# A change to a kernel

A Trainium2 kernel in raw Bass. Each change is traced through the code before it is run; then its result is given, and at the end why.

## The inputs

From the reference program:

~~~python
D_MODEL = 1024
BATCH = 1
SEQ = 512
DEPTH = 1
DEC_BATCH = 8
DEC_SEQ = 8
PAST_LEN = 4096
PAGE_SIZE = 128
BRANCH_W = 512
CHUNK = 128
GM_GROUPS = 8
GM_HD = BRANCH_W // GM_GROUPS
RW_HEADS = 8
RW_HD = BRANCH_W // RW_HEADS
RW_W_LORA = 64
RW_A_LORA = 64
RW_G_LORA = 128
RW_COLS = 3 * BRANCH_W + RW_W_LORA + RW_A_LORA + RW_G_LORA
XA_HEADS = 4
XA_HD = BRANCH_W // XA_HEADS
N_MEM = 256
N_BRANCH = 3
IN_COLS = 2 * BRANCH_W + RW_COLS + BRANCH_W + N_BRANCH * D_MODEL
IN_SPLITS = (BRANCH_W, 2 * BRANCH_W, 2 * BRANCH_W + RW_COLS, 3 * BRANCH_W + RW_COLS)
RW_SPLITS = (BRANCH_W, 2 * BRANCH_W, 3 * BRANCH_W, 3 * BRANCH_W + RW_W_LORA,
             3 * BRANCH_W + RW_W_LORA + RW_A_LORA)
N_GROUPS = 4
EXP_PER_GROUP = 8
EXP_TOPK = 2
EXP_FF = 512
RMS_EPS = 1e-6
LN_EPS = 1e-5
GN_EPS = 64e-5
kernel_name = "hybrid_gmlp_rwkv7_memxattn_hiermoe_step"
~~~

The reference program's inputs, by name, type and shape:

~~~text
x_prompt: float32 [1, 512, 1024]
x_sample: float32 [8, 8, 1024]
state_rwkv_S: float32 [1, 8, 8, 64, 64]
state_rwkv_shift: float32 [1, 8, 1792]
cache_mem_k: float32 [1, 8, 256, 4, 128]
cache_mem_v: float32 [1, 8, 256, 4, 128]
mem_prompt: float32 [1, 256, 1024]
norm1_g: float32 [1, 1024]
w_in: float32 [1, 1024, 6400]
gate_b: float32 [1, 3072]
gm_ln_g: float32 [1, 512]
gm_ln_b: float32 [1, 512]
gm_ws: float32 [1, 8, 128, 128]
gm_bs: float32 [1, 8, 128]
rw_mu: float32 [1, 1792]
rw_w0: float32 [1, 512]
rw_w2: float32 [1, 64, 512]
rw_a0: float32 [1, 512]
rw_a2: float32 [1, 64, 512]
rw_g2: float32 [1, 128, 512]
rw_k_k: float32 [1, 512]
rw_k_a: float32 [1, 512]
rw_r_k: float32 [1, 8, 64]
rw_lnx_g: float32 [1, 512]
rw_lnx_b: float32 [1, 512]
xa_wk: float32 [1, 1024, 512]
xa_wv: float32 [1, 1024, 512]
w_branch: float32 [1, 3, 512, 1024]
w_out: float32 [1, 1024, 1024]
norm2_g: float32 [1, 1024]
rg_w: float32 [1, 1024, 4]
rg_b: float32 [1, 4]
re_w: float32 [1, 4, 1024, 8]
re_b: float32 [1, 4, 8]
e_wg: float32 [1, 4, 8, 1024, 512]
e_wu: float32 [1, 4, 8, 1024, 512]
e_wd: float32 [1, 4, 8, 512, 1024]
final_g: float32 [1024]
~~~

## The kernel

This version passes the check below. Parts that the changes do not touch are left out, as marked.

~~~python
from contextlib import ExitStack
import concourse.bass as bass
import concourse.mybir as mybir
import numpy as np
from concourse.alu_op_type import AluOpType as ALU
ACT = mybir.ActivationFunctionType
AX = mybir.AxisListType
F32 = mybir.dt.float32
F32R = mybir.dt.float32r
I32 = mybir.dt.int32
U32 = mybir.dt.uint32
D = 1024
KD = D // 128
SEQ = 512
DB, DS = 8, 8
NS = DB * DS
NT = SEQ + NS
W = 512
NB = W // 128
TILES = [(128 * t, 128) for t in range(SEQ // 128)] + [(SEQ, NS)]
C = 64
NC = SEQ // C
RW = 3 * W + 256
RB = RW // 128
HD = 64
CH = 128
GG = 8
NM = 256
XH = 4
# ... lines 30 to 50 left out
    def done(self, instruction, name):
        assert self.names[self.next % len(self.names)] == name, (self.names[self.next % len(self.names)], name)
        self.next += 1
        instruction.then_inc(self.sem, 1)
    def wait(self, engine, name, i=0):
        value = i * len(self.names) + (self.ahead * len(self.names) + self.at[name])
        if isinstance(i, int):
            engine.wait_ge(self.sem, value)
        else:
            await_round(engine, self.sem, value)
# ... lines 61 to 64 left out
        self.engine, self.sem, self.base, self.n = engine, sem, 0, 0
# ... lines 66 to 76 left out
def unit_plan():
    chunks, units = [], []
    def add(kind, src, width, parts, tiles=KD):
        chunks.append((kind, src, width, tiles))
        step = width // parts
        for p in range(parts):
            n = sum(u[0] == kind for u in units)
            units.append((kind, n, len(chunks) - 1, p * step, (p + 1) * step, tiles))
# ... lines 85 to 92 left out
    for dp in range(D // 256):
        for b in range(3):
            add("merge", ("merge", (b, dp)), 256, 2, KD + NB)
    for c in range(D // W):
        add("out", ("out", c * W), W, 2)
    return chunks, units
def build(nc, x_prompt, x_sample, state_rwkv_S, state_rwkv_shift, cache_mem_k, cache_mem_v, mem_prompt,
# ... lines 100 to 104 left out
    ctx = ExitStack()
    with ctx:
# ... lines 107 to 109 left out
            cursor[0] += (nbytes + 63) // 64 * 64
            assert cursor[0] <= 229368, cursor[0]
            return at
        def sb(name, shape, dtype=F32, at=None):
            n = 4
            for s in shape[1:]:
                n *= s
# ... lines 117 to 123 stand in the diff
        before = sb("before", [128, 128])
        same_head = sb("same_head", [128, 128])
        low_s = sb("low_s", [128, 2, 64])
        up_s = sb("up_s", [128, 2, 64])
        up_i = sb("up_i", [128, 2, 64])
        own = sb("own", [128, DB])
        restart = sb("restart", [128, NT])
        par = sb("par", [128, P_END])
        bs_t = sb("bs_t", [128, GG])
        bs_s = sb("bs_s", [NS, GG])
        ssq = sb("ssq", [128, 8])
        rstd = sb("rstd", [128, 8])
        xnh_at = place(4 * KD * NT)
        xnl_at = place(4 * KD * NT)
        xnh = sb("xnh", [128, KD, NT], F32R, xnh_at)
        xnl = sb("xnl", [128, KD, NT], F32R, xnl_at)
# ... lines 140 to 151 left out
        rows = sb("rows", [P_GB + 24, 128], F32, z3 + 28672)
        okr = sb("bsn", [GG, 128], F32, z3 + 29184)
        pt = sb("pt", [128, RB, 585], F32, z + 18432)
# ... lines 155 to 209 left out
        wsn = sb("wsn", [NS, GG, NS], F32, z3 + 28672)
        wst = sb("wst", [NS, GG, NS], F32, z3 + 30720)
# ... lines 212 to 215 left out
        qt = sb("qt", [128, XH, NT], F32, z3)
        mn = sb("mn", [128, 2, D], F32, z3 + 9216)
        qm = sb("qm", [128, XH, NT], F32, z3 + 9216)
        mth = sb("mth", [128, KD, NM], F32R, z3 + 18432)
        mtl = sb("mtl", [128, KD, NM], F32R, z3 + 26624)
# ... lines 221 to 228 left out
        oh = sb("oh", [128, 3 * NB, NT], F32R, z3)
        ol = sb("ol", [128, 3 * NB, NT], F32R, z3 + 27648)
        mt = sb("mt", [128, KD, NT], F32, z)
        gate = [sb(f"gate{n}", [128, NT], F32, z + 18432 + 2304 * n) for n in range(2)]
        prod = sb("prod", [128, NT], F32, z + 18432 + 4608)
        assert z3 + 55296 <= 229368
        mh = sb("mh", [128, KD, NT], F32R, xnh_at)
        ml = sb("ml", [128, KD, NT], F32R, xnl_at)
# ... lines 237 to 241 left out
        xt2 = sb("xt2", [128, KD, NT], F32, z)
        g2b = sb("g2b", [128, D], F32, z + 18432)
        wr = sb("wr", [128, KD, NG + EX], F32, z + 22528)
# ... lines 245 to 279 left out
        xs = [sb("xs0", [128, KD, 2 * CAP], F32R, xnh_at + 32768), sb("xs1", [128, KD, 2 * CAP], F32R, z3 + 36864)]
# ... lines 281 to 299 left out
        xs32 = sb("xs32", [128, KD, CAP], F32, z3 + 36864)
# ... lines 301 to 306 left out
        chunks, units = unit_plan()
        RWKV_UNITS = 7
        kinds = [u[0] for u in units]
        first_unit = {k: kinds.index(k) for k in kinds}
# ... lines 311 to 319 left out
        hi_ready, lo_ready, unit_used = sem("hi_ready"), sem("lo_ready"), sem("unit_used")
        blocks_done = sem("blocks_done")
        state_ready = sem("state_ready")
        act_evac = Steps(sem("act_evac"), [u for u, k in enumerate(kinds) if k != "wv" and k != "out"])
        dve_evac = Steps(sem("dve_evac"), [u for u, k in enumerate(kinds) if k not in ("u", "v", "wk")])
# ... lines 325 to 331 left out
        act_r = Steps(sem("act_r"), [("row", n) for n in range(4)] + [("pt", b) for b in range(RB)] + ["tanh", "ad", "gd"]
                      + [(w, b) for b in range(NB) for w in ("z", "a")] + [("sq", b) for b in range(NB)] + ["root"]
                      + [(w, b) for b in range(NB) for w in ("e1", "e2", "e3")])
        dve_r = Steps(sem("dve_r"), ["prev"] + [("mixed", b) for b in range(RB)]
# ... lines 336 to 366 left out
        act_m = Steps(sem("act_m"), [("oh", n) for n in range(3)] + ["mh0", "mh1"])
        dve_m = Steps(sem("dve_m"), [("ol", n) for n in range(3)] + ["ml0", "ml1"])
# ... lines 369 to 392 left out
        def moe_sp(sp):
# ... lines 394 to 408 left out
            sp.wait_ge(hi_ready, len(units))
            sp.wait_ge(lo_ready, len(units))
            first(0, 0, 0)
            first(0, 1, 1)
            sp.wait_ge(unit_used, len(units))
# ... lines 414 to 444 left out
            sp.dma_start(y_sample.rearrange("b t d -> (b t) d"), h[0:NS, 4, :]).then_inc(stored, 16)
            sp.wait_ge(stored, 16 * (6 + NB + 5))
        def moe_pe(pe):
            dve_evac.wait(pe, len(units) - 1)
# ... lines 449 to 460 left out
            for t, (t0, tn) in enumerate(TILES):
                for k in range(KD):
                    mm = pe.matmul(psum[4][0:tn, 36 * t:36 * t + 36], xt2[:, k, t0:t0 + tn], wr[:, k, :],
                                   start=(k == 0), stop=(k == KD - 1))
# ... lines 465 to 475 left out
            with pe.Fori(0, ROUNDS) as i:
                for s in range(2):
                    await_round(pe, gathered[s], 16 * i + 16)
                    for k in range(KD):
# ... lines 480 to 483 left out
                    for q in range(4):
                        dve_e.wait(pe, ("lo", s, q), i)
                        for k in range(KD):
                            for part in (wh, wl):
                                mm = pe.matmul(psum[q // 2][:, 256 * (q % 2):256 * (q % 2) + 256], xs[s][:, k, :],
                                               part[:, q % 3, 256 * k:256 * k + 256],
                                               start=(k == 0 and part is wh), stop=(k == KD - 1 and part is wl))
# ... lines 491 to 504 left out
                    for q in (4, 5):
                        dve_e.wait(pe, ("lo", s, q), i)
                        for c in range(2):
                            for k in range(2):
                                for part in (wh, wl):
                                    mm = pe.matmul(psum[4 + c][:, :], hs[:, 2 * (q - 4) + k, :],
                                                   part[:, q % 3, 1024 * k + 512 * c:1024 * k + 512 * c + 512],
                                                   start=(q == 4 and k == 0 and part is wh), stop=(q == 5 and k == 1 and part is wl))
# ... lines 513 to 578 left out
        def e_part(part, q):
            return part[:, q % 3, :].rearrange("p (k n) -> p k n", n=256)
        def moe_dve(dve, seq):
            dve_evac.wait(dve, len(units) - 1)
# ... lines 583 to 605 left out
            seq(dve.tensor_tensor(lg[0:NS, 4, :], psum[4][0:NS, 4 * n36:5 * n36], rb[0:NS, :], ALU.add))
            dve_t.done(dve.tensor_copy(lg8[:, :, 0:NG], lg[:, :, 0:NG]), "lg")
            dve_t.wait(dve, "lg")
            def top(src, n):
                for t in range(5):
                    last = dve.max(mx[n][:, t, :], src[:, t, :])
                seq(last)
                for t in range(5):
                    last = dve.max_index(mi[n][:, t, :], mx[n][:, t, :], src[:, t, :])
                seq(last)
# ... lines 616 to 644 left out
            dve_t.done(dve.tensor_tensor(sel[0:NS, 4, :], oh12[0:NS, 0, 4, :], oh12[0:NS, 1, 4, :], ALU.add), "sel")
# ... lines 646 to 741 left out
                    pool_e.done(pool.tensor_copy(is_[:, s:s + 1], tab[:, :, :].rearrange("p j e -> p (j e)")[:, bass.ds(2 * i + s, 1)]), ("is", s))
# ... lines 743 to 765 left out
        def general_pe(pe):
            with pe.If(some_overflow(pe)):
                with pe.Fori(0, EX) as e:
                    with pe.Fori(0, MORE) as j:
                        r = MORE * e + j
                        await_round(pe, more_gathered, 16 * r + 16)
                        for k in range(KD):
# ... lines 773 to 776 left out
                        for n in range(2):
                            for k in range(KD):
                                mm = pe.matmul(psum[n][0:CAP, :], xs32[:, k, :], slots[n][:, FF * k:FF * k + FF],
                                               start=(k == 0), stop=(k == KD - 1))
# ... lines 781 to 829 left out
        block = ctx.enter_context(nc.Block())
        @block.sync
        def _(sp):
            def chunk(j):
                kind, (what, where), width, _ = chunks[j]
                if j >= 2:
                    last = max(n for n, u in enumerate(units) if u[2] == j - 2)
                    sp.wait_ge(hi_ready, last + 1)
                    sp.wait_ge(lo_ready, last + 1)
                slot = ring[:, j % 2, :]
                if what == "merge":
                    b, dp = where
                    c = COL_G + b * D + dp * 256
                    sp.dma_start(slot[:, 0:KD * 256].rearrange("p (k n) -> p k n", n=256),
                                 w_in_v[:, :, c:c + 256]).then_inc(slot_loaded[j % 2], 16)
                    sp.dma_start(slot[:, KD * 256:(KD + NB) * 256].rearrange("p (k n) -> p k n", n=256),
# ... lines 846 to 849 left out
                sp.dma_start(slot[:, 0:KD * width].rearrange("p (k n) -> p k n", n=width),
# ... lines 851 to 856 left out
            sp.dma_start(x_sb[0:NS, 4, :], x_sample.rearrange("b t d -> (b t) d")).then_inc(x_loaded, 16)
            sp.dma_start(g1b[:, :], norm1_g.to_broadcast([128, D])).then_inc(g1_loaded, 16)
            for at, src in ((P_MU, rw_mu), (P_W0, rw_w0), (P_A0, rw_a0), (P_KK, rw_k_k), (P_KA, rw_k_a),
                            (P_RK, rw_r_k.rearrange("a h n -> a (h n)")), (P_GB, gate_b)):
                v = src.rearrange("a (c p) -> (a c) p", p=128)
                sp.dma_start(rows[at:at + v.shape[0], :], v).then_inc(par_loaded, 16)
# ... lines 863 to 865 left out
            for b in range(DB):
                sp.dma_start(bs_s[DS * b:DS * b + DS, :], gm_bs[0, :, 0:DS].rearrange("g t -> t g"),
# ... lines 868 to 901 left out
            for b in range(DB):
                sp.dma_start(wsn[DS * b:DS * b + DS, :, DS * b:DS * b + DS],
                             gm_ws[0, :, 0:DS, 0:DS].rearrange("g t s -> t g s")).then_inc(diag_loaded, 16)
# ... lines 905 to 907 left out
            store(gmlp_v_out[0].rearrange("b t w -> (b t) w"), vg[0:NS, 4, :])
# ... lines 909 to 913 left out
            act_evac.wait(sp, first_unit["wk"] + 1)
            store(mem_k_out[0, 0].rearrange("(m p) h d -> p m (h d)", p=128), kn[:, :, :])
            chunk(9)
            dve_evac.wait(sp, first_unit["wv"] + 1)
            store(mem_v_out[0, 0].rearrange("(m p) h d -> p m (h d)", p=128), vn[:, :, :])
            for n in range(2 * DB):
                src = (cache_mem_k if n < DB else cache_mem_v)[0, n % DB].rearrange("(m p) h d -> p m (h d)", p=128)
                if n == 0:
                    sp.wait_ge(unit_used, first_unit["wv"] + 2)
# ... lines 923 to 930 left out
            sp.wait_ge(unit_used, first_unit["out"])
            for t in range(4):
                sp.dma_start(h[:, t, :], x_prompt[0, 128 * t:128 * t + 128, :]).then_inc(x2_loaded, 16)
            sp.dma_start(h[0:NS, 4, :], x_sample.rearrange("b t d -> (b t) d")).then_inc(x2_loaded, 16)
            moe_sp(sp)
        @block.tensor
# ... lines 937 to 951 stand in the diff
                                pe.matmul(part, w_h, xh_(k, cols), start=(k == 0), stop=False)
                                pe.matmul(part, w_h, xl_(k, cols), start=False, stop=False)
                                mm = pe.matmul(part, w_l, xh_(k, cols), start=False, stop=(k == nk - 1))
                        return mm
                    def xn_(t):
# ... lines 957 to 969 stand in the diff
                        out = banks[t // 2][0:tn, 256 * (t % 2):256 * (t % 2) + 256]
                        for k in range(KD):
                            w_h, w_l = whi[:, 256 * k:256 * k + 256], wlo[:, 256 * k:256 * k + 256]
                            pe.matmul(out, hi_[:, k, t0:t0 + tn], w_h, start=(k == 0), stop=False)
                            pe.matmul(out, lo_[:, k, t0:t0 + tn], w_h, start=False, stop=False)
                            mm = pe.matmul(out, hi_[:, k, t0:t0 + tn], w_l, start=False, stop=(k == KD - 1))
                else:
                    for m in range(2):
                        out = banks[0][:, 256 * m:256 * m + 256]
                        for k in range(KD):
# ... lines 980 to 982 left out
                            mm = pe.matmul(out, mth[:, k, 128 * m:128 * m + 128], w_l, start=False, stop=(k == KD - 1))
# ... lines 984 to 991 left out
            pe.transpose(psum[7][:, 0:npar], rows[0:npar, :], ident[0:npar, 0:npar])
# ... lines 993 to 999 left out
                    mm = pe.transpose(psum[n % 7][:, 128 * k:128 * k + tn],
                                      x_sb[0:tn, t, 512 * g + 128 * k:512 * g + 128 * k + 128], ident[0:tn, 0:tn])
                pe_n1.done(mm, ("turned", t, g))
            dve_n1.wait(pe, ("lo", 4, 1))
            act_n1.wait(pe, "bs")
            pe.wait_ge(rw_loaded, 16 * 8)
# ... lines 1006 to 1011 stand in the diff
            for n in range(4):
                for b in range(4 * n, min(4 * n + 4, RB)):
                    mm = pe.transpose(psum[n][0:9, 128 * (b % 4):128 * (b % 4) + 128], pt[:, b, 512:585:9], ident[:, :])
                pe_r.done(mm, f"shift_out{n}")
            act_r.wait(pe, "ad")
            act_r.wait(pe, ("row", 3))
            for b in range(NB):
                if b >= 2:
                    act_r.wait(pe, ("a", b - 2))
                for w, p in (("z", 0), ("a", 64)):
                    n = 4 + 2 * (b % 2) + p // 64
                    pe.matmul(psum[n][:, :], w2[p:p + 64, 128 * b:128 * b + 128], wa[p:p + 64, 0:SEQ], start=True, stop=True)
                    mm = pe.matmul(psum[n - 4][:, 0:NS], w2[p:p + 64, 128 * b:128 * b + 128], wa[p:p + 64, SEQ:NT],
# ... lines 1025 to 1027 left out
            for b in range(NB):
                act_r.wait(pe, ("sq", b))
                if b >= 2:
                    dve_r.wait(pe, ("cut", b - 2))
                n = 4 + 2 * (b % 2)
                pe.matmul(psum[n][:, :], same_head[:, :], o_gm[:, b, 0:SEQ], start=True, stop=True)
                mm = pe.matmul(psum[n + 1][:, 0:NS], same_head[:, :], o_gm[:, b, SEQ:NT], start=True, stop=True)
                pe_r.done(mm, ("heads", b))
            for b in range(NB):
                dve_r.wait(pe, ("rk", b))
# ... lines 1038 to 1042 left out
            dve_r.wait(pe, "bonus")
            def each_head():
                for b in range(NB):
                    for p in (0, 64):
                        yield b, slice(p, p + 64)
            def scores(pe_t, act_t, i, sample):
# ... lines 1049 to 1061 left out
                for src, bank, col in ((vc, 3, 0), (bc, 3, 256), (kc, 4, 0)):
                    for b, q in each_head():
                        pe.matmul(psum[bank][q, col + 64 * b:col + 64 * b + 64], src[q, b, :], i64[q, :], start=True, stop=True)
# ... lines 1065 to 1069 left out
                for n in levels:
# ... lines 1071 to 1073 left out
                    last = n == levels[-1]
                    for b, q in each_head():
                        if not last:
# ... lines 1077 to 1079 left out
                        elif last:
# ... lines 1081 to 1168 left out
            act_evac.wait(pe, first_unit["v"] + 1)
# ... lines 1170 to 1174 left out
            for g in range(GG):
                mm = pe.transpose(psum[2][0:NS, NS * g:NS * g + NS], wsn[:, g, :], ident[0:NS, 0:NS])
# ... lines 1177 to 1185 left out
            for t, (t0, tn) in enumerate(TILES):
                dve_g.wait(pe, ("o", t))
                if t >= 3:
                    act_g.wait(pe, ("o", t - 3))
                for b in range(NB):
                    mm = pe.transpose(psum[t % 3][:, 128 * b:128 * b + tn], ug[0:tn, t, 128 * b:128 * b + 128],
                                      ident[0:tn, 0:tn])
# ... lines 1193 to 1198 stand in the diff
                if n >= 2:
                    dve_x.wait(pe, ("lo", *MG[n - 2]))
                for k in range(4):
                    mm = pe.transpose(bank[:, 128 * k:128 * k + 128], mn[:, m, 512 * g + 128 * k:512 * g + 128 * k + 128],
                                      ident[:, :])
                pe_x.done(mm, ("mem", m, g))
            dve_x.wait(pe, ("lo", 1, 1))
            units_of("wk", "wv")
            act_evac.wait(pe, first_unit["wk"] + 1)
            dve_evac.wait(pe, first_unit["wv"] + 1)
# ... lines 1209 to 1213 left out
            def score(t, t0, tn):
                for x in range(XH):
                    mm = pe.matmul(psum[x // 2][0:tn, NM * (x % 2):NM * (x % 2) + NM], qt[:, x, t0:t0 + tn], ktm[:, x, :],
# ... lines 1217 to 1237 left out
            for b in range(DB):
# ... lines 1239 to 1249 left out
                for x in range(XH):
                    mm = pe.matmul(psum[x // 2][0:NS, NM * (x % 2):NM * (x % 2) + NM], qm[:, x, NS * b:NS * b + NS],
# ... lines 1252 to 1254 left out
            for n in range(8):
                mm = pe.transpose(psum[2][:, NS * n:NS * n + NS], prob[0:NS, n // 2, 128 * (n % 2):128 * (n % 2) + 128],
                                  ident[0:NS, 0:NS])
            pe_x.done(mm, "sturned")
            act_x.wait(pe, "sturned")
            for b in range(DB):
                pe.wait_ge(kv_loaded[b % 4], 16 * (b // 4 + 3))
                for x in range(XH):
                    for m in range(2):
                        mm = pe.matmul(psum[4][:, NS * x + DS * b:NS * x + DS * b + DS], kvs[:, b % 4, m, 128 * x:128 * x + 128],
                                       prt[:, 2 * x + m, DS * b:DS * b + DS], start=(m == 0), stop=(m == 1))
                pe_v.done(mm, ("v", b))
            act_x.wait(pe, "so")
            dve_m.wait(pe, ("ol", 2))
# ... lines 1269 to 1279 left out
        def unit_raw(u):
            _, _, j, c0, c1, tiles = units[u]
            width = chunks[j][2]
            return ring[:, j % 2, 0:tiles * width].rearrange("p (k n) -> p k n", n=width)[:, :, c0:c1]
        def unit_part(part, u):
            _, _, _, c0, c1, tiles = units[u]
            return part[:, u % 3, 0:tiles * (c1 - c0)].rearrange("p (k n) -> p k n", n=c1 - c0)
        def chunk_count(j):
            return sum(16 * (2 if chunks[n][0] == "merge" else 1) for n in range(j % 2, j + 1, 2))
        def heads3(ap):
            return ap.rearrange("p (h n) -> p h n", n=64)
        @block.scalar
        def _(act):
            seq = Sequence(act, act_seq)
            upto = split_plan()
            def split(u):
                j = units[u][2]
                act.wait_ge(slot_loaded[j % 2], chunk_count(j))
# ... lines 1298 to 1312 left out
            for n, (t, g) in enumerate(TG):
                t0, tn = TILES[t]
                pe_n1.wait(act, ("turned", t, g))
                act_n1.done(act.activation(xnh[:, 4 * g:4 * g + 4, t0:t0 + tn],
                                           psum[n % 7][:, :].rearrange("p (k n) -> p k n", n=128)[:, :, 0:tn],
                                           ACT.Copy), ("hi", t, g))
# ... lines 1319 to 1325 stand in the diff
                act_r.done(act.activation(sho[:, 512 * n:512 * n + w_], psum[n][0:9, 0:w_], ACT.Copy), ("row", n))
            for b in range(RB):
                dve_r.wait(act, ("mixed", b))
                act_r.done(act.activation(pt[:, b, 0:NT], mix[b % 2][:, :], ACT.Copy), ("pt", b))
            act_r.wait(act, ("pt", RB - 1))
            act_r.done(act.activation(wa[0:64, :], pt[0:64, 12, 0:NT], ACT.Tanh), "tanh")
            act_r.done(act.activation(wa[64:128, :], pt[64:128, 12, 0:NT], ACT.Copy), "ad")
            act_r.done(act.activation(pt[:, 13, 0:NT], pt[:, 13, 0:NT], ACT.Sigmoid), "gd")
            for b in range(NB):
                for w, p, dst, c in (("z", 0, sig, P_W0), ("a", 64, aa, P_A0)):
# ... lines 1336 to 1339 left out
                    act.activation(dst[:, b, 0:SEQ], psum[n][:, :], ACT.Sigmoid, bias=par[:, c + b:c + b + 1])
                    act_r.done(act.activation(dst[:, b, SEQ:NT], psum[n - 4][:, 0:NS], ACT.Sigmoid,
                                              bias=par[:, c + b:c + b + 1]), (w, b))
            for b in range(NB):
                dve_r.wait(act, ("kk", b))
                act_r.done(act.activation(o_gm[:, b, :], o_rw[:, b, :], ACT.Square), ("sq", b))
            dve_r.wait(act, ("cut", NB - 1))
            act_r.done(act.activation(o_gm[:, :, :], o_gm[:, :, :], ACT.Sqrt), "root")
            for b in range(NB):
                dve_r.wait(act, ("sum", b))
                if b >= 1:
                    dve_r.wait(act, ("done", b - 1))
                act_r.done(act.activation(e1[:, :], tmp1[:, :], ACT.Exp, scale=-DECAY), ("e1", b))
                dve_r.wait(act, ("less", b))
                act_r.done(act.activation(tmp2[:, :], tmp2[:, :], ACT.Exp, scale=-DECAY), ("e2", b))
                act_r.done(act.activation(tmp1[:, :], tmp1[:, :], ACT.Exp, scale=DECAY), ("e3", b))
            dve_r.wait(act, "bonus")
            dve_r.wait(act, ("done", NB - 1))
            def block_start(i, act_t, cols, rcols, sg):
                act.activation(ar[:, :, 0, :], o_rw[:, :, cols], ACT.Copy)
                act_t.done(act.activation(ar[:, :, 1, :], rcols, ACT.Copy), "ar")
                act.activation(bc[:, :, :], o_gm[:, :, cols], ACT.Copy)
# ... lines 1362 to 1371 left out
            with act.Fori(0, NC) as i:
                await_round(act, blocks_done, i + 1)
                block_start(i, act_b, bass.ds(i * C, C), pt[:, 0:NB, bass.ds(i * C, C)], pt[:, 13, bass.ds(i * C, C)])
# ... lines 1375 to 1392 left out
            block_start(0, act_s, slice(SEQ, NT), pt[:, 0:NB, SEQ:NT], pt[:, 13, SEQ:NT])
# ... lines 1394 to 1404 left out
            act_s.done(act.activation(o_rw[:, :, SEQ:NT], heads3(psum[7][:, 256:512]), ACT.Copy), "out")
            for u in range(first_unit["u"], first_unit["v"] + 2):
                upto(u + 3, split)
                act.wait_ge(unit_used, u + 1)
                if u == first_unit["u"]:
                    act.wait_ge(stored, 16 * (3 + NB))
# ... lines 1411 to 1419 stand in the diff
                act_g.done(act.activation(wt[:, 4 * n:4 * n + 4, :], psum[n][:, :].rearrange("p (g n) -> p g n", n=128),
                                          ACT.Copy), f"w{n}")
            pe_g.wait(act, "ws")
            act_g.done(act.activation(wst[:, :, :], psum[2][0:NS, :].rearrange("p (g n) -> p g n", n=NS), ACT.Copy), "ws")
            dve_g.wait(act, "var")
            act_g.done(act.activation(mv[:, :, 1], mv[:, :, 1], ACT.Sqrt), "root")
            for t, (t0, tn) in enumerate(TILES):
                pe_g.wait(act, ("turned", t))
                act_g.done(act.activation(o_gm[:, :, t0:t0 + tn],
                                          psum[t % 3][:, :].rearrange("p (b n) -> p b n", n=128)[:, :, 0:tn], ACT.Copy), ("o", t))
            for u in range(first_unit["q"], first_unit["q"] + 2):
# ... lines 1431 to 1437 stand in the diff
                                          psum[6 + n % 2][:, :].rearrange("p (k n) -> p k n", n=128), ACT.Copy), ("hi", m, g))
            for u in range(first_unit["wk"], first_unit["wv"] + 2):
                upto(min(u + 3, len(units)), split)
# ... lines 1441 to 1447 stand in the diff
                                          psum[6 + m][:, :].rearrange("p (x n) -> p x n", n=128), ACT.Copy), f"kt{m}")
            def exps(name, tn):
                dve_x.wait(act, ("max", name) if name is not None else "smax")
                for x in range(XH):
                    e = act.activation(prob[0:tn, x, :], psum[x // 2][0:tn, NM * (x % 2):NM * (x % 2) + NM], ACT.Exp,
                                       bias=smx[0:tn, 1, x:x + 1], scale=128 ** -0.5, accum_out=smx[0:tn, 2, x:x + 1])
# ... lines 1454 to 1466 left out
            exps(None, NS)
            pe_x.wait(act, "sturned")
            act_x.done(act.activation(prt[:, :, 0:NS], psum[2][:, :].rearrange("p (n t) -> p n t", t=NS), ACT.Copy), "sturned")
            pe_v.wait(act, ("v", DB - 1))
            act_x.done(act.activation(o_xa[:, :, SEQ:NT], psum[4][:, 0:XH * NS].rearrange("p (x t) -> p x t", t=NS),
                                      ACT.Copy), "so")
            act_x.wait(act, "so")
            for n, o in enumerate((o_gm, o_rw, o_xa)):
                act_m.done(act.activation(oh[:, NB * n:NB * n + NB, :], o[:, :, :], ACT.Copy), ("oh", n))
            for u in range(first_unit["merge"], first_unit["out"]):
                upto(min(u + 3, len(units)), split)
                act.wait_ge(unit_used, u + 1)
                n = units[u][1]
                b, d = (n // 2) % 3, 2 * (n // 6) + n % 2
# ... lines 1481 to 1488 stand in the diff
                act_m.done(act.activation(mh[:, 4 * n:4 * n + 4, :], mt[:, 4 * n:4 * n + 4, :], ACT.Copy), f"mh{n}")
            for u in range(first_unit["out"], len(units)):
                upto(min(u + 3, len(units)), split)
            moe_act(act, seq)
        @block.vector
        def _(dve):
# ... lines 1495 to 1509 left out
                                                     ALU.mult, ALU.mult), ("xn", t))
            act_n1.wait(dve, "par")
            dve_n1.done(dve.tensor_scalar(par[:, P_OK:P_END], par[:, P_KA:P_KA + 4], -1.0, 1.0, ALU.mult, ALU.add), "ok")
            for n, (t, g) in enumerate(TG):
                t0, tn = TILES[t]
                act_n1.wait(dve, ("hi", t, g))
                dve_n1.done(dve.tensor_tensor(xnl[:, 4 * g:4 * g + 4, t0:t0 + tn],
                                              psum[n % 7][:, :].rearrange("p (k n) -> p k n", n=128)[:, :, 0:tn],
                                              xnh[:, 4 * g:4 * g + 4, t0:t0 + tn].bitcast(F32), ALU.subtract), ("lo", t, g))
            samples = lambda b: pt[:, b, SEQ + 1:585].rearrange("p (s t) -> p s t", t=DS + 1)
            dve_n1.wait(dve, ("lo", 4, 1))
            seq(dve.memset(pt[:, :, 0:1], 0.0))
            pe_r.wait(dve, "shift_in")
            for b in range(RB):
                last = dve.tensor_copy(samples(b)[:, :, 0], psum[6][:, DB * b:DB * b + DB])
            dve_r.done(last, "prev")
# ... lines 1526 to 1536 stand in the diff
            pe_r.wait(dve, "shift_out3")
            act_evac.wait(dve, RWKV_UNITS - 1)
            for b in range(RB):
                m = mix[b % 2]
                if b >= 2:
                    act_r.wait(dve, ("pt", b - 2))
                m_s = m[:, SEQ:NT].rearrange("p (s t) -> p s t", t=DS)
                dve.tensor_tensor(m[:, 0:SEQ], pt[:, b, 0:SEQ], pt[:, b, 1:SEQ + 1], ALU.subtract)
                seq(dve.tensor_tensor(m_s, samples(b)[:, :, 0:DS], samples(b)[:, :, 1:DS + 1], ALU.subtract))
                mu = par[:, P_MU + b:P_MU + b + 1]
                dve.scalar_tensor_tensor(m[:, 0:SEQ], m[:, 0:SEQ], mu, pt[:, b, 1:SEQ + 1], ALU.mult, ALU.add)
                dve_r.done(dve.scalar_tensor_tensor(m_s, m_s, mu, samples(b)[:, :, 1:DS + 1], ALU.mult, ALU.add), ("mixed", b))
            for b in range(NB):
                act_r.wait(dve, ("pt", NB + b))
                dve_r.done(dve.tensor_scalar(o_rw[:, b, :], pt[:, NB + b, 0:NT], par[:, P_KK + b:P_KK + b + 1], None, ALU.mult),
                           ("kk", b))
            for b in range(NB):
                pe_r.wait(dve, ("heads", b))
                n = 4 + 2 * (b % 2)
                dve.tensor_scalar(o_gm[:, b, 0:SEQ], psum[n][:, :], 1e-24, None, ALU.max)
                dve_r.done(dve.tensor_scalar(o_gm[:, b, SEQ:NT], psum[n + 1][:, 0:NS], 1e-24, None, ALU.max), ("cut", b))
            act_r.wait(dve, "root")
            seq(dve.reciprocal(o_gm[:, :, :], o_gm[:, :, :]))
            dve_r.done(dve.tensor_tensor(o_rw[:, :, :], o_rw[:, :, :], o_gm[:, :, :], ALU.mult), "unit")
            dve_r.wait(dve, "unit")
            for b in range(NB):
                r_, k_ = pt[:, b, 0:NT], pt[:, NB + b, 0:NT]
                if b >= 1:
                    dve_r.wait(dve, ("done", b - 1))
                dve_r.done(dve.tensor_tensor_scan(tmp1[:, :], restart[:, :], sig[:, b, :], 0.0, ALU.mult, ALU.add), ("sum", b))
                dve_r.wait(dve, ("sum", b))
                dve_r.done(dve.tensor_tensor(tmp2[:, :], tmp1[:, :], sig[:, b, :], ALU.subtract), ("less", b))
                dve_r.wait(dve, ("less", b))
# ... lines 1570 to 1572 left out
                dve_r.done(dve.scalar_tensor_tensor(sig[:, b, :], r_, par[:, P_RK + b:P_RK + b + 1], k_, ALU.mult, ALU.mult),
# ... lines 1574 to 1576 left out
                dve_r.wait(dve, ("rk", b))
                dve.tensor_copy(wcp[:, b, :], e1[:, C - 1:SEQ:C])
                dve.tensor_copy(wcs[:, b, :], e1[:, SEQ + DS - 1:NT:DS])
# ... lines 1580 to 1582 left out
                dve_r.done(dve.scalar_tensor_tensor(o_rw[:, b, :], o_rw[:, b, :], -1.0, tmp2[:, :], ALU.mult, ALU.mult),
                           ("done", b))
            dve_r.wait(dve, ("done", NB - 1))
            pe_r.wait(dve, ("bonus", NB - 1))
            dve_r.done(dve.tensor_copy(bon[:, :, :], psum[0][:, 0:NB * (NC + 1)].rearrange("p (c b) -> p c b", b=NB)), "bonus")
            dve_r.wait(dve, "bonus")
# ... lines 1589 to 1594 left out
            def masks(i, pe_t, dve_t, levels, m):
# ... lines 1596 to 1606 left out
                for n in levels:
                    pe_t.wait(dve, ("level", n), i)
                    lv = psum[0][:, :].rearrange("p (b x n) -> p b x n", x=2, n=C)
                    if n != levels[-1]:
                        last = dve.tensor_copy(ptt[:, :, 0, :], lv[:, :, 0, :])
                    if n > 0:
                        dve_t.wait(dve, ("level", n - 1), i)
                        last = dve.tensor_tensor(ptt[:, :, 1, :], ptt[:, :, 1, :], lv[:, :, 1, :], ALU.add)
                    dve_t.done(last, ("level", n))
# ... lines 1616 to 1629 left out
            with dve.Fori(0, NC) as i:
                seq.enter(i, 10)
                await_round(dve, blocks_done, i + 1)
                dve.tensor_copy(kc[:, :, :], pt[:, NB:2 * NB, bass.ds(i * C, C)])
                dve_b.done(dve.tensor_copy(vc[:, :, :], pt[:, 2 * NB:3 * NB, bass.ds(i * C, C)]), "copied")
# ... lines 1635 to 1647 left out
            dve.tensor_copy(kc[:, :, :], pt[:, NB:2 * NB, SEQ:NT])
            dve_s.done(dve.tensor_copy(vc[:, :, :], pt[:, 2 * NB:3 * NB, SEQ:NT]), "copied")
# ... lines 1650 to 1653 left out
            def keep_own(name, dst):
                for b in range(NB):
                    pe_s.wait(dve, (name, b))
                    seq(dve.tensor_tensor(big[b][:, :, :], heads3(psum[1 + b][:, :]), own_, ALU.mult))
                    dve_s.done(dve.tensor_reduce(dst[:, b, :], big[b][:, :, :].rearrange("p s i -> p i s"), AX.X, ALU.add),
# ... lines 1659 to 1666 left out
            for b in range(NB):
                if b >= 2:
                    pe_s.wait(dve, ("sn", b - 2))
                for n, src in enumerate((ut, vt)):
                    last = dve.tensor_tensor(big[2 * (b % 2) + n][:, :, :], src[:, b, :].unsqueeze(1).to_broadcast([128, DB, HD]),
                                             own_, ALU.mult)
                dve_s.done(last, ("spread", b))
# ... lines 1674 to 1686 left out
            for u in range(first_unit["u"], first_unit["v"] + 2):
                upto(u + 3, split)
                dve.wait_ge(unit_used, u + 1)
            act_evac.wait(dve, first_unit["v"] + 1)
# ... lines 1691 to 1703 left out
            for t, (_, tn) in enumerate(TILES):
                pe_g.wait(dve, ("s", t))
                if t >= 1:
                    dve_g.wait(dve, ("o", t - 1))
                bias = (bs_s if t == 4 else bs_t)[0:tn, :].unsqueeze(2).to_broadcast([tn, GG, HD])
                seq(dve.tensor_tensor(heads3(gtmp[0:tn, :]), heads3(psum[3 + t][0:tn, :]), bias, ALU.add))
                dve_g.done(dve.tensor_tensor(ug[0:tn, t, :], ug[0:tn, t, :], gtmp[0:tn, :], ALU.mult), ("o", t))
            for u in range(first_unit["q"], first_unit["q"] + 2):
                upto(u + 3, split)
                dve.wait_ge(unit_used, u + 1)
# ... lines 1714 to 1723 stand in the diff
                dve_x.done(dve.tensor_tensor(mtl[cut], psum[6 + n % 2][:, :].rearrange("p (k n) -> p k n", n=128),
                                             mth[cut].bitcast(F32), ALU.subtract), ("lo", m, g))
            for u in range(first_unit["wk"], first_unit["wv"] + 2):
                upto(min(u + 3, len(units)), split)
# ... lines 1728 to 1734 stand in the diff
                                             psum[g][0:tn, :].rearrange("p (x n) -> p x n", n=NM), AX.X, ALU.max)
                seq(last)
                dve_x.done(dve.tensor_scalar(smx[0:tn, 1, :], smx[0:tn, 0, :], -(128 ** -0.5), None, ALU.mult), name)
            def normalise(tn, name):
                seq(dve.reciprocal(smx[0:tn, 3, :], smx[0:tn, 2, :]))
                dve_x.done(dve.tensor_tensor(prob[0:tn, :, :], prob[0:tn, :, :],
                                             smx[0:tn, 3, :].unsqueeze(2).to_broadcast([tn, XH, NM]), ALU.mult), name)
# ... lines 1742 to 1749 left out
            for x in range(XH):
                last = dve.tensor_copy(qm[:, x, :].rearrange("p (b n) -> p b n", n=NS + DS)[:, :, 0:DS],
                                       qt[:, x, SEQ:NT].rearrange("p (b n) -> p b n", n=DS))
            dve_x.done(last, "qm")
# ... lines 1754 to 1757 left out
            maxima(NS, "smax")
            act_x.wait(dve, "sp")
            normalise(NS, "sp")
            dve_x.done(dve.tensor_copy(smx[0:NS, 0, :], smx[0:NS, 1, :]), "sturned")
            for n, o in enumerate((o_gm, o_rw, o_xa)):
                act_m.wait(dve, ("oh", n))
                dve_m.done(dve.tensor_tensor(ol[:, NB * n:NB * n + NB, :], o[:, :, :], oh[:, NB * n:NB * n + NB, :].bitcast(F32),
                                             ALU.subtract), ("ol", n))
# ... lines 1766 to 1780 stand in the diff
                dve_evac.done(last, u)
            for n in range(2):
                act_m.wait(dve, f"mh{n}")
                dve_m.done(dve.tensor_tensor(ml[:, 4 * n:4 * n + 4, :], mt[:, 4 * n:4 * n + 4, :],
                                             mh[:, 4 * n:4 * n + 4, :].bitcast(F32), ALU.subtract), f"ml{n}")
            for u in range(first_unit["out"], len(units)):
                upto(min(u + 3, len(units)), split)
# ... lines 1788 to 1794 stand in the diff
                hv = h[0:NS, 4, c0:c0 + 256]
                dve_evac.done(dve.tensor_tensor(hv, hv, banks[2][0:NS, 0:256], ALU.add), u)
            moe_dve(dve, seq)
        @block.gpsimd
        def _(pool):
            seq = Sequence(pool, pool_seq)
# ... lines 1801 to 1815 left out
            for p in (0, 64):
                select(own[p:p + 64, :], [[-DS, DB]], 0, 1, ALU.is_ge, 0.0)
                select(own[p:p + 64, :], [[DS, DB]], DS - 1, -1, ALU.is_ge, 0.0)
            for m, sign, op in ((low_s, 1, ALU.is_gt), (up_s, -1, ALU.is_gt), (up_i, -1, ALU.is_ge)):
# ... lines 1820 to 1822 left out
                seq(pool.tensor_tensor(m[:, 1, :].rearrange("p (b s) -> p b s", s=DS), m[:, 0, :].rearrange("p (b s) -> p b s", s=DS),
                                       own[:, :].unsqueeze(2).to_broadcast([128, DB, DS]), ALU.mult))
            seq(pool.memset(restart[:, :], 1.0))
            seq(pool.memset(restart[:, 0:SEQ:C], 0.0))
            pool.memset(restart[:, SEQ:NT:DS], 0.0).then_inc(consts_ready, 1)
            def bonus(src):
                return pool.tensor_tensor(bv[:, :, :], vt[:, :, :], src.unsqueeze(2).to_broadcast([128, NB, C]), ALU.mult)
            dve_r.wait(pool, "bonus")
# ... lines 1831 to 1842 left out
            pool_g.done(pool.affine_select(out=wsn[:, :, :], in_=wsn[:, :, :], compare_op=ALU.is_ge, fill=0.0, base=0,
                                           pattern=[[0, GG], [-1, NS]], channel_multiplier=1), "causal")
# ... lines 1845 to 1849 left out
_OUTS = [(1, SEQ, D), (DB, DS, D), (1, 1, 2 * NB, HD, HD), (1, 1, RW), (1, 1, NM, XH, 128), (1, 1, NM, XH, 128),
         (1, DB, 2 * NB, HD, HD), (1, DB, RW), (1, DB, DS, W)]
# ... lines 1852 to 1867 left out
~~~

## The check

Each version is built for the chip and then run in the instruction-level simulator with its race detector on. The run must end, and the outputs must be finite and agree with the reference within bounds. A version can fail by a data race, a semaphore race, a deadlock, NaN or inf, wrong values, a read of memory that it has not written, or a refusal by the build. The simulator fills memory that was never written with NaN and refuses most reads of bytes that still belong to an earlier tile.

## Change 1, to the kernel above

~~~diff
--- before.py
+++ after.py
@@ -117,7 +117,16 @@
             return nc.alloc_sbuf_tensor_at(name, shape, dtype, offset=place(n) if at is None else at)
         def sem(name):
             return ctx.enter_context(nc.semaphore(name))
-        psum = [ctx.enter_context(nc.psum_tensor(f"bank{b}", [128, 512], F32)) for b in range(8)]
+        banks8 = ctx.enter_context(nc.psum_tensor("bank", [128, 8, 512], F32))
+        psum = [banks8[:, b, :] for b in range(8)]
+        def pair(u, m):
+            return banks8[:, 4 * (u % 2) + 2 * m:4 * (u % 2) + 2 * m + 2, :]
+        def prompt_of(u, m):
+            return pair(u, m)[:, :, 0:256]
+        def sample_of(u, m):
+            return pair(u, m)[:, 1, 256:256 + NS]
+        def two(ap):
+            return ap.rearrange("p (a n) -> p a n", a=2)
         ident = sb("ident", [128, 128])
         i64 = sb("i64", [128, 64])
         ones = sb("ones", [128, 128])
@@ -937,15 +946,15 @@
         def _(pe):
             def unit(u):
                 kind, n, _, c0, c1, tiles = units[u]
-                banks = psum[3 * (u % 2):3 * (u % 2) + 3]
+                banks = psum[4 * (u % 2):4 * (u % 2) + 4]
                 whi, wlo = (t[:, u % 3, :] for t in (wh, wl))
                 pe.wait_ge(lo_ready, u + 1)
                 for e in (act_evac, dve_evac):
                     if u >= 2 and u - 2 in e.at:
                         e.wait(pe, u - 2)
                 if kind in ("rwkv", "q", "merge"):
-                    def rows(tile0, wcols, nk, xh_, xl_, out512, out64):
-                        for part, cols in ((out512, slice(0, SEQ)), (out64, slice(SEQ, NT))):
+                    def rows(tile0, wcols, nk, xh_, xl_, m):
+                        for part, cols in ((pair(u, m)[:, 0, 0:256], slice(0, 256)), (pair(u, m)[:, 1, 0:320], slice(256, NT))):
                             for k in range(nk):
                                 w_h = whi[:, (tile0 + k) * (c1 - c0) + wcols:(tile0 + k) * (c1 - c0) + wcols + 128]
                                 w_l = wlo[:, (tile0 + k) * (c1 - c0) + wcols:(tile0 + k) * (c1 - c0) + wcols + 128]
@@ -957,13 +966,11 @@
                         return lambda k, cols: t[:, k, cols]
                     if kind == "merge":
                         b = (n // 2) % 3
-                        rows(0, 0, KD, xn_(xnh), xn_(xnl), banks[0][:, :], banks[2][:, 0:NS])
-                        mm = rows(KD, 0, NB, lambda k, c: oh[:, NB * b + k, c], lambda k, c: ol[:, NB * b + k, c],
-                                  banks[1][:, :], banks[2][:, NS:2 * NS])
+                        rows(0, 0, KD, xn_(xnh), xn_(xnl), 0)
+                        mm = rows(KD, 0, NB, lambda k, c: oh[:, NB * b + k, c], lambda k, c: ol[:, NB * b + k, c], 1)
                     else:
                         for m in range(2):
-                            mm = rows(0, 128 * m, KD, xn_(xnh), xn_(xnl), banks[m][:, :],
-                                      banks[2][:, NS * m:NS * m + NS])
+                            mm = rows(0, 128 * m, KD, xn_(xnh), xn_(xnl), m)
                 elif kind in ("u", "v", "out"):
                     hi_, lo_ = (mh, ml) if kind == "out" else (xnh, xnl)
                     for t, (t0, tn) in enumerate(TILES):
@@ -1006,6 +1013,7 @@
             for b in range(RB):
                 mm = pe.transpose(psum[6][:, DB * b:DB * b + DB], shn[:, 128 * b:128 * b + 128], ident[0:DB, 0:DB])
             pe_r.done(mm, "shift_in")
+            dve_r.wait(pe, "prev")
             units_of("rwkv")
             act_evac.wait(pe, RWKV_UNITS - 1)
             dve_evac.wait(pe, RWKV_UNITS - 1)
@@ -1193,6 +1201,8 @@
                 pe_g.done(mm, ("turned", t))
             act_g.wait(pe, ("o", 4))
             units_of("q")
+            act_evac.wait(pe, first_unit["q"] + 1)
+            dve_evac.wait(pe, first_unit["q"] + 1)
             pe.wait_ge(mem_loaded, 32)
             for n, (m, g) in enumerate(MG):
                 bank = psum[6 + n % 2]
@@ -1319,7 +1329,7 @@
             for u in range(RWKV_UNITS):
                 upto(min(u + 3, RWKV_UNITS), split)
                 act.wait_ge(unit_used, u + 1)
-                act_evac.done(act.activation(pt[:, 2 * u, 1:SEQ + 1], psum[3 * (u % 2)][:, :], ACT.Copy), u)
+                act_evac.done(act.activation(two(pt[:, 2 * u, 1:SEQ + 1]), prompt_of(u, 0), ACT.Copy), u)
             for n in range(4):
                 pe_r.wait(act, f"shift_out{n}")
                 w_ = min(512, RW - 512 * n)
@@ -1411,9 +1421,9 @@
                 _, n, _, c0, c1, _ = units[u]
                 dst = ug if kinds[u] == "u" else vg
                 for m in range(2):
-                    act.activation(dst[:, 2 * m:2 * m + 2, c0:c1], psum[3 * (u % 2) + m][:, :].rearrange("p (t n) -> p t n", n=256),
+                    act.activation(dst[:, 2 * m:2 * m + 2, c0:c1], psum[4 * (u % 2) + m][:, :].rearrange("p (t n) -> p t n", n=256),
                                    ACT.Gelu_apprx_tanh)
-                act_evac.done(act.activation(dst[0:NS, 4, c0:c1], psum[3 * (u % 2) + 2][0:NS, 0:256],
+                act_evac.done(act.activation(dst[0:NS, 4, c0:c1], psum[4 * (u % 2) + 2][0:NS, 0:256],
                                              ACT.Gelu_apprx_tanh), u)
             for n in range(2):
                 pe_g.wait(act, f"w{n}")
@@ -1431,7 +1441,7 @@
                 upto(u + 3, split)
                 act.wait_ge(unit_used, u + 1)
                 n = units[u][1]
-                act_evac.done(act.activation(qt[:, 2 * n, 0:SEQ], psum[3 * (u % 2)][:, :], ACT.Copy), u)
+                act_evac.done(act.activation(two(qt[:, 2 * n, 0:SEQ]), prompt_of(u, 0), ACT.Copy), u)
             for n, (m, g) in enumerate(MG):
                 pe_x.wait(act, ("mem", m, g))
                 act_x.done(act.activation(mth[:, 4 * g:4 * g + 4, 128 * m:128 * m + 128],
@@ -1441,7 +1451,7 @@
                 if kinds[u] == "wk":
                     act.wait_ge(unit_used, u + 1)
                     act_evac.done(act.activation(kn[:, :, units[u][3]:units[u][4]],
-                                                 psum[3 * (u % 2)][:, :].rearrange("p (m n) -> p m n", n=256), ACT.Copy), u)
+                                                 psum[4 * (u % 2)][:, :].rearrange("p (m n) -> p m n", n=256), ACT.Copy), u)
             for m in range(2):
                 pe_x.wait(act, f"kt{m}")
                 act_x.done(act.activation(ktm[:, :, 128 * m:128 * m + 128],
@@ -1481,8 +1491,8 @@
                 bias = par[:, P_GB + KD * b + d:P_GB + KD * b + d + 1]
                 if n >= 2:
                     dve_evac.wait(act, u - 2)
-                act.activation(gate[n % 2][:, 0:SEQ], psum[3 * (u % 2)][:, :], ACT.Sigmoid, bias=bias)
-                act_evac.done(act.activation(gate[n % 2][:, SEQ:NT], psum[3 * (u % 2) + 2][:, 0:NS], ACT.Sigmoid, bias=bias), u)
+                act.activation(two(gate[n % 2][:, 0:SEQ]), prompt_of(u, 0), ACT.Sigmoid, bias=bias)
+                act_evac.done(act.activation(gate[n % 2][:, SEQ:NT], sample_of(u, 0), ACT.Sigmoid, bias=bias), u)
             dve_evac.wait(act, first_unit["out"] - 1)
             act.wait_ge(unit_used, first_unit["out"])
             for n in range(2):
@@ -1526,11 +1536,9 @@
             for u in range(RWKV_UNITS):
                 upto(min(u + 3, RWKV_UNITS), split)
                 dve.wait_ge(unit_used, u + 1)
-                banks = psum[3 * (u % 2):3 * (u % 2) + 3]
-                dve.tensor_copy(pt[:, 2 * u + 1, 1:SEQ + 1], banks[1][:, :])
+                dve.tensor_copy(two(pt[:, 2 * u + 1, 1:SEQ + 1]), prompt_of(u, 1))
                 for m in range(2):
-                    last = dve.tensor_copy(samples(2 * u + m)[:, :, 1:DS + 1],
-                                           banks[2][:, NS * m:NS * m + NS].rearrange("p (s t) -> p s t", t=DS))
+                    last = dve.tensor_copy(samples(2 * u + m)[:, :, 1:DS + 1], sample_of(u, m).rearrange("p (s t) -> p s t", t=DS))
                 dve_evac.done(last, u)
             dve_evac.wait(dve, RWKV_UNITS - 1)
             dve_r.wait(dve, "prev")
@@ -1714,10 +1722,10 @@
                 if u == first_unit["q"]:
                     act_g.wait(dve, ("o", 4))
                     dve.wait_ge(stored, 16 * (4 + NB))
-                n, banks = units[u][1], psum[3 * (u % 2):3 * (u % 2) + 3]
-                dve.tensor_copy(qt[:, 2 * n + 1, 0:SEQ], banks[1][:, :])
-                dve_evac.done(dve.tensor_copy(qt[:, 2 * n:2 * n + 2, SEQ:NT],
-                                              banks[2][:, 0:2 * NS].rearrange("p (m t) -> p m t", t=NS)), u)
+                n = units[u][1]
+                dve.tensor_copy(two(qt[:, 2 * n + 1, 0:SEQ]), prompt_of(u, 1))
+                dve.tensor_copy(qt[:, 2 * n, SEQ:NT], sample_of(u, 0))
+                dve_evac.done(dve.tensor_copy(qt[:, 2 * n + 1, SEQ:NT], sample_of(u, 1)), u)
             for n, (m, g) in enumerate(MG):
                 act_x.wait(dve, ("hi", m, g))
                 cut = (slice(None), slice(4 * g, 4 * g + 4), slice(128 * m, 128 * m + 128))
@@ -1728,7 +1736,7 @@
                 if kinds[u] == "wv":
                     dve.wait_ge(unit_used, u + 1)
                     dve_evac.done(dve.tensor_copy(vn[:, :, units[u][3]:units[u][4]],
-                                                  psum[3 * (u % 2)][:, :].rearrange("p (m n) -> p m n", n=256)), u)
+                                                  psum[4 * (u % 2)][:, :].rearrange("p (m n) -> p m n", n=256)), u)
             def maxima(tn, name):
                 for g in range(2):
                     last = dve.tensor_reduce(smx[0:tn, 0, 2 * g:2 * g + 2],
@@ -1766,15 +1774,15 @@
             for u in range(first_unit["merge"], first_unit["out"]):
                 upto(min(u + 3, len(units)), split)
                 act_evac.wait(dve, u)
-                n, banks = units[u][1], psum[3 * (u % 2):3 * (u % 2) + 3]
+                n = units[u][1]
                 b, d = (n // 2) % 3, 2 * (n // 6) + n % 2
                 if n == 0:
                     dve_m.wait(dve, ("ol", 2))
                 else:
                     dve_evac.wait(dve, u - 1)
                 dst = mt[:, d, :] if b == 0 else prod[:, :]
-                dve.tensor_tensor(dst[:, 0:SEQ], gate[n % 2][:, 0:SEQ], banks[1][:, :], ALU.mult)
-                last = dve.tensor_tensor(dst[:, SEQ:NT], gate[n % 2][:, SEQ:NT], banks[2][:, NS:2 * NS], ALU.mult)
+                dve.tensor_tensor(two(dst[:, 0:SEQ]), two(gate[n % 2][:, 0:SEQ]), prompt_of(u, 1), ALU.mult)
+                last = dve.tensor_tensor(dst[:, SEQ:NT], gate[n % 2][:, SEQ:NT], sample_of(u, 1), ALU.mult)
                 if b > 0:
                     seq(last)
                     last = dve.tensor_tensor(mt[:, d, :], mt[:, d, :], prod[:, :], ALU.add)
@@ -1788,7 +1796,7 @@
                 dve.wait_ge(unit_used, u + 1)
                 dve.wait_ge(x2_loaded, 16 * 5)
                 c0 = chunks[units[u][2]][1][1] + units[u][3]
-                banks = psum[3 * (u % 2):3 * (u % 2) + 3]
+                banks = psum[4 * (u % 2):4 * (u % 2) + 4]
                 for m in range(2):
                     hv = h[:, 2 * m:2 * m + 2, c0:c0 + 256]
                     dve.tensor_tensor(hv, hv, banks[m][:, :].rearrange("p (t n) -> p t n", n=256), ALU.add)
~~~

### Trace

1. The hunks in order.
- Allocation: eight bank tensors become one `[128, 8, 512]` tensor, `psum[b]` becomes a view, and `pair`, `prompt_of`, `sample_of`, `two` are added.
- `unit`: `banks` now starts at `4 * (u % 2)`. `rows` writes columns 0:256 to the first bank of a pair and 256:576 to the second, at 0:320.
- Calls of `rows`: `m` replaces the two outputs.
- PE gains a wait on `"prev"` before rwkv units, and on both evacuations of the second q unit before the memory transposes.
- ACT: rwkv, u/v, q, wk and gate reads are moved.
- DVE: rwkv, q, wv, merge and out reads are moved. The q sample copy is split into two.

2. Size and banks. One bank holds 512 fp32 = 2048 bytes, so the new tensor is 16384 bytes per partition, all of PSUM. View `b` starts at bank `b`. For u=0, pair 0 is banks 0,1 and pair 1 is banks 2,3. For u=1 they are 4,5 and 6,7. For u=6 they are 0 to 3 again. The largest output of a unit's matmul is 320 columns in one bank, so no matmul of a unit crosses a bank.

3. Do `rows` and its readers agree on columns? Token 255 is at bank 0 column 255, token 256 at bank 1 column 0, token 511 at column 255, and tokens 512 to 575 at 256 to 319. `prompt_of` gives `[128, 2, 256]`, and `two(...)` of 512 columns gives the same shape. `sample_of` gives 64 columns, and `rearrange("p (s t) -> p s t", t=DS)` makes it 8 by 8. The values are placed correctly.

4. Does a `start` flag destroy another partial sum? The Trainium skill's PSUM page says that the flag clears written-bits over the whole bank in the quadrants written. Here each bank of a pair holds one group: 0:256 in the first, 0:320 in the second, run to `stop` before the next opens. Prompt and sample columns of the second bank are in the same group. In u/v/out, two completed groups share a bank as before, and the fifth tile uses bank 2 or 6. No accumulation is lost.

5. Operand legality. Multi-bank reads step along the free dimension inside PSUM, with partitions still in dim 0. The merge product has one PSUM input, `prompt_of(u, 1)`, and two SBUF operands. The gate writes SBUF. These are legal for ACT and DVE.

6. Reuse of banks 6 and 7 at rwkv unit 1. `shift_in` transposes into bank 6, and DVE copies it before `dve_r.done(last, "prev")`. The added `dve_r.wait(pe, "prev")` stands before `units_of("rwkv")`. The copy waits only for earlier norm work and `shift_in`, which PE has already issued, so there is no cycle. Bank 7 held parameter transposes: DVE waits `"par"` before the `"lo"` steps, and PE waits `("lo", 4, 1)` and `"bs"`. These are closed.

7. Reuse of a half by later units. Unit 2 waits for both evacuations of unit 0; unit 6 waits for those of unit 4. After unit 6 both evacuations of 6 are waited for before banks 0 to 3 receive `shift_out`. Each half is free when rewritten.

8. Who reads inside one rwkv unit? Both engines start on `wait_ge(unit_used, u + 1)`. ACT runs `act.activation(two(pt[:, 2 * u, 1:SEQ + 1]), prompt_of(u, 0), ACT.Copy)`. For u=0 that reads banks 0 and 1. DVE copies `prompt_of(u, 1)`, banks 2 and 3, then for m=0 copies `sample_of(u, 0)`, bank 1 columns 256:320. Is there a wait between the ACT read of bank 1 and this DVE read? The printed DVE loop has only `unit_used`; `act_evac` is waited for at `RWKV_UNITS - 1`, before the mixing, so only afterwards. Nothing orders the pair.

9. Do disjoint columns excuse it? The skill's PSUM page says they do not: two engines on one bank and quadrant at once raise a collision, ScalarE read against VectorE read included, even at disjoint columns. In the old layout ACT read bank 0 and DVE read banks 1 and 2, so they were disjoint. The new layout puts ACT and DVE on bank 1 for u=0, bank 5 for u=1 and bank 1 for u=6.

10. Could timing keep them apart? DVE first copies 512 fp32 elements from PSUM, about (120+512)/0.96 = 658 ns by the skill's cycle table. ACT needs about (172+512)/1.2 = 570 ns. With equal starts ACT barely finishes first. Each engine first runs `upto(...)` splits of its own, so the starts can differ, and that gap is not an order. The overlap is possible on some schedules, and a checker that counts bank reads by dependency finds it on all.

11. Unit 7, the first u unit, is odd and writes banks 4, 5, 6 where it wrote 3, 4, 5. The sample stage's last printed read is bank 7 at 256:512. The waits before these units and any bank 6 reader are left out, so this stays undecided. Bank 7 is not written by u or v units.

12. Gating stage to q. DVE reads `psum[3 + t]`, banks 3 to 7, and PE waits each `("o", t)` before its transposes, then `act_g.wait(pe, ("o", 4))`. Unit 11 may write 4 to 7. After unit 12 PE waits for both evacuations, then transposes into 6 and 7. ACT and DVE reach those evacuations before any `("mem", m, g)` wait. Their `upto(15)` splits need the wk chunk, whose issue point is left out; no printed line gives a cycle.

13. The q evacuation repeats step 8: ACT reads banks 4,5 for u=11 while DVE reads `sample_of(u, 0)` in bank 5, again without an ACT-to-DVE wait.

14. Merge: ACT reads pair 0, `act_evac.wait(dve, u)` precedes DVE's read of pair 1, and the banks differ. At wk/wv, writer and reader both use bank 0 or 4. Before merge, PE waits `"so"` and `("ol", 2)`, which follow the earlier PSUM reads in engine order. Out units read banks `4 * (u % 2)` to +2, matching the writer, and `moe_pe` waits for the last evacuation.

15. Weighing: addresses, accumulation, reuse and the printed waits hold. The one fault on printed lines is the unordered ACT and DVE reading of one PSUM bank in rwkv units, met first at u=0, and again in q. Whether the check counts read against read is the main doubt. The forecast is a PSUM bank conflict, with a pass as the close alternative.

Verdict before the run: it fails with a data race (chance of passing: 49 in 100).

### Result

The version failed with a data race.

~~~text
PsumBankConflict: PSUM bank conflict (core 0): Activation READ(bank) and the earlier DVE READ(bank) both use PSUM bank 1, partitions 0-31, and nothing orders them: the earlier instruction is DVE instruction #39 and engine Activation is only synchronized with DVE instructions through #35.
Prior Instruction I-7152 : DVE TensorCopy out=[dt.float32@pt_77_set+514:[[8190, 128], [9, 8], [1, 8]]] in=[dt.float32@bank_set+768:[[4096, 128], [1, 64]]] 
Current Instruction I-6264 : ACT Activation wait:S[unit_used]>=1 out=[dt.float32@pt_77_set+1:[[8190, 128], [1, 512]]] in=[dt.float32@bank_set:[[4096, 128], [512, 2], [1, 256]], 0, 1, 0] func=ActivationFunctionType.Copy  update:S[act_evac]++1
~~~

## Trying a fix

Step 8 found it: DVE #39, I-7152, reads `bank_set+768`, bank 1 column 256, as `sample_of(0, 0)`; ACT I-6264 reads banks 0 and 1. A wait for ACT's evacuation must precede that copy. Step 13 names the same slip in q, mended here too.

~~~diff
--- before.py
+++ after.py
@@ -1538,4 +1538,5 @@
                 dve.wait_ge(unit_used, u + 1)
                 dve.tensor_copy(two(pt[:, 2 * u + 1, 1:SEQ + 1]), prompt_of(u, 1))
+                act_evac.wait(dve, u)
                 for m in range(2):
                     last = dve.tensor_copy(samples(2 * u + m)[:, :, 1:DS + 1], sample_of(u, m).rearrange("p (s t) -> p s t", t=DS))
@@ -1725,4 +1726,5 @@
                 n = units[u][1]
                 dve.tensor_copy(two(qt[:, 2 * n + 1, 0:SEQ]), prompt_of(u, 1))
+                act_evac.wait(dve, u)
                 dve.tensor_copy(qt[:, 2 * n, SEQ:NT], sample_of(u, 0))
                 dve_evac.done(dve.tensor_copy(qt[:, 2 * n + 1, SEQ:NT], sample_of(u, 1)), u)
~~~

ACT finishes its bank reads before DVE touches the shared bank, and PE already waits for both evacuations before reusing it. ACT's evacuation waits for `unit_used` and for splits that DVE has likely already served, so no cycle appears. `act_evac` has a step for every rwkv and q unit. The remaining risk is a hidden conflict on bank 6 at unit 7, where the waits are left out. A pass is likelier. Chance of passing: 80 in 100.

The patched version passed the check.

The pass confirms that ordering ACT's read before DVE's `sample_of(u, 0)` copy removes the reported fault in rwkv. The wait in q went in with it, so the run does not test the need for that wait alone. The try says that ACT's evacuation "must" come first, but the rule needs only an order between the two reads, in either direction. The patch cures it and keeps the change's bank layout. The copies of `sample_of(u, 1)` also stand behind the wait, though they read a bank that ACT does not read. The forecast's unit 7 risk and its "likely" about splits rested on left-out lines; neither gave an error. No chip run was made.

## Why change 1 failed

The message supplies the rule: two engines on one PSUM bank need an order even when both only read; the Trainium skill's PSUM page gives the same. Before the change, in rwkv and q units, ACT read the first bank of three and DVE the other two.

A chip can be harmed whenever the reads overlap in time: that page gives a collision error and wrong data for a ScalarE read against a VectorE read, disjoint columns included (this kernel on a chip: not run).

The trace in hindsight. The forecast was right. Steps 8 and 9 decided it, and both hold. The result settles the doubt of step 15: the check does count read against read. Step 10 left open which engine comes first; the checker met DVE first. Steps 11 and 12 rested partly on left-out lines; the patched version keeps that bank layout, and the simulator accepted it there. The q fault of step 13 was never run to a message of its own; the patched version orders those reads too.

To carry over. When a change repacks PSUM results so that one bank holds data for both ACT and DVE, list each engine's reads by bank, not by column, and look for a wait between every ACT and DVE pair on the same bank, reads against reads included.
